# A change to a kernel

A Trainium2 kernel in Tile. Each change is traced through the code before it is run; then its result is given, and at the end why.

## The inputs

From the reference program:

~~~python
D_MODEL = 1024
BATCH = 1
SEQ = 512
DEPTH = 1
PLE_DIM = 256
CHUNK = 128
A_GROUPS = 8
A_GROUP_DIM = D_MODEL // A_GROUPS
A_WIDTH = A_GROUPS * A_GROUP_DIM
B_HEADS = 8
B_QK_DIM = 64
B_V_DIM = 2 * B_QK_DIM
B_QK_WIDTH = B_HEADS * 2 * B_QK_DIM
B_WIDTH = B_HEADS * B_V_DIM
Q_BLOCK = 128
ROPE_THETA = 10000.0
LN_EPS = 1e-5
RMS_EPS = 1e-5
DEEPNORM_ALPHA = (2 * DEPTH) ** 0.25
DEEPNORM_BETA = (8 * DEPTH) ** -0.25
IN_SIZES = (A_WIDTH, A_WIDTH, A_WIDTH, B_QK_WIDTH, B_QK_WIDTH, B_WIDTH, B_WIDTH, D_MODEL, D_MODEL)
IN_WIDTH = sum(IN_SIZES)
IN_OFFSETS = tuple(int(o) for o in np.cumsum(IN_SIZES)[:-1])
B_V_OFFSET = 3 * A_WIDTH + 2 * B_QK_WIDTH
kernel_name = "hybrid_gmlp_diffattn_gated_deepnorm"
_drawn_inputs = setup_inputs
def setup_inputs(seed: int = 0) -> dict:
    key = jax.random.key(seed)
    ks = jax.random.split(key, 24)
    f32 = jnp.float32
    nrm = lambda k, shape, scale: jax.random.normal(k, shape, f32) * scale
    x = nrm(ks[0], (BATCH, SEQ, D_MODEL), 1.0)
    p = nrm(ks[1], (DEPTH, BATCH, SEQ, PLE_DIM), 1.0)
    offset = jax.random.randint(ks[2], (BATCH, 1), 0, 1024, dtype=jnp.int32)
    positions = offset + jnp.arange(SEQ, dtype=jnp.int32)[None, :]
    w_in = nrm(ks[3], (DEPTH, D_MODEL, IN_WIDTH), D_MODEL ** -0.5)
    w_in = w_in.at[:, :, B_V_OFFSET:B_V_OFFSET + B_WIDTH].multiply(DEEPNORM_BETA)
    a_ln_g = 1.0 + nrm(ks[4], (DEPTH, A_WIDTH), 0.05)
    a_ln_b = nrm(ks[5], (DEPTH, A_WIDTH), 0.02)
    a_w_s = nrm(ks[6], (DEPTH, A_GROUPS, CHUNK, CHUNK), CHUNK ** -0.5)
    a_b_s = 1.0 + nrm(ks[7], (DEPTH, A_GROUPS, CHUNK), 0.1)
    b_lam_q1 = nrm(ks[8], (DEPTH, B_QK_DIM), 0.1)
    b_lam_k1 = nrm(ks[9], (DEPTH, B_QK_DIM), 0.1)
    b_lam_q2 = nrm(ks[10], (DEPTH, B_QK_DIM), 0.1)
    b_lam_k2 = nrm(ks[11], (DEPTH, B_QK_DIM), 0.1)
    b_subln_g = 1.0 + nrm(ks[12], (DEPTH, B_V_DIM), 0.05)
    w_branch_a = nrm(ks[13], (DEPTH, A_WIDTH, D_MODEL), A_WIDTH ** -0.5 * DEEPNORM_BETA)
    w_branch_b = nrm(ks[14], (DEPTH, B_WIDTH, D_MODEL), B_WIDTH ** -0.5 * DEEPNORM_BETA)
    w_out = nrm(ks[15], (DEPTH, D_MODEL, D_MODEL), D_MODEL ** -0.5 * DEEPNORM_BETA)
    w_ple = nrm(ks[16], (DEPTH, PLE_DIM, D_MODEL), PLE_DIM ** -0.5 * DEEPNORM_BETA)
    w_ple_gate = nrm(ks[17], (DEPTH, D_MODEL, D_MODEL), D_MODEL ** -0.5)
    ln_g = 1.0 + nrm(ks[18], (DEPTH, D_MODEL), 0.05)
    ln_b = nrm(ks[19], (DEPTH, D_MODEL), 0.02)
    return {"x": x, "p": p, "positions": positions, "w_in": w_in,
            "a_ln_g": a_ln_g, "a_ln_b": a_ln_b, "a_w_s": a_w_s, "a_b_s": a_b_s,
            "b_lam_q1": b_lam_q1, "b_lam_k1": b_lam_k1, "b_lam_q2": b_lam_q2, "b_lam_k2": b_lam_k2,
            "b_subln_g": b_subln_g, "w_branch_a": w_branch_a, "w_branch_b": w_branch_b,
            "w_out": w_out, "w_ple": w_ple, "w_ple_gate": w_ple_gate,
            "ln_g": ln_g, "ln_b": ln_b}
def setup_inputs(seed=0):
    import zlib
    import numpy as np
    out = dict(_drawn_inputs(seed))
    spreads = {}
    factors = {'a_ln_g': 36.242,
     'a_ln_b': 64.0,
     'a_b_s': 8.0,
     'b_lam_q1': 7.441,
     'b_lam_k1': 24.402,
     'b_lam_q2': 38.399,
     'b_lam_k2': 12.436,
     'b_subln_g': 21.502,
     'ln_b': 2.847}
    for name, (base, spread) in spreads.items():
        noise = np.random.default_rng([zlib.crc32(name.encode()), seed]).standard_normal(out[name].shape)
        drawn = base * np.exp(spread * noise) if base else spread * noise
        out[name] = __import__('jax').numpy.asarray(drawn.astype(out[name].dtype))
    for name, factor in factors.items():
        out[name] = (out[name] * factor).astype(out[name].dtype)
    return out
~~~

## The kernel

This version passes the check below.

~~~python
import heapq
import math
from contextlib import ExitStack
import numpy as np
import concourse.bass as bass
import concourse.tile as tile
from concourse import mybir
from concourse._compat import with_exitstack
from concourse.masks import make_identity
F32 = mybir.dt.float32
F32R = mybir.dt.float32r
BF16 = mybir.dt.bfloat16
I32 = mybir.dt.int32
AF = mybir.ActivationFunctionType
OP = mybir.AluOpType
AX = mybir.AxisListType
P = 128
D = 1024
T = 512
KT = D // P
NT = T // P
NH = 8
DK = 64
HALF = DK // 2
PLE = 256
ALPHA = 2.0 ** 0.25
LAM_INIT = 0.2
EPS = 1e-5
BIG = 1e30
WARM = 9
GATE = 6
ASK = 14
EARLY_ASK = ("k", "q", "zb")
HIGH = (2,)
LOW = (12,)
ROPE = (2, 6, 8, 14, 18)
STACK = (14, 4)
SWAP = 172
BEGIN = 14
STRETCH = 1.0
PERIOD = (13, 16, 20, 23)
COMBINE = (10, 10, 13, 11)
TURN = (23, 24, 32, 27)
VALUES = (34, 36, 41, 41)
TAIL = (2, 14, 26, 44)
NORM = (4, 50, 148, 172)
SPLITS = {"wb": ((4, 7), (13, 16)), "": ((1, 4), (8, 12))}
BEHIND = (8, 14)
GELU = 22
SILU = (20,)
SPATIAL = (222, 22)
MAKE = (2, 26, 146, 170, 290, 314, 440, 490)
TABLES = (30, 44)
TURN_K = (8, 11, 14, 17, 20, 26, 30)
TURN_Q = (36, 40, 44, 48, 54, 60, 64)
LAMBDAS = (130, 250, 334, 344)
FIRST_GATE = 168
SUMS_OF_X = (60, 66, 76, 82, 112, 118, 98, 104)
SUMS_OF_Y = (90, 120, 150, 180, 250, 268, 286, 304)
XS = (2, 8, 30, 13)
EARLY = 1
HELD = 3
CUT_YB = (2, 6)
CUT_YA = (4, 6)
GATES_B = (14, 40, 62, 126)
RESIDUE = (30, 18)
def two_pi_parts():
    rest, parts = 2.0 * math.pi, []
    for bits in (5, 1, 7, 7):
        e = math.floor(math.log2(rest)) - bits + 1
        q = math.floor(rest / 2.0 ** e) * 2.0 ** e
        parts.append(q)
        rest -= q
    parts.append(float(np.float32(rest)))
    return parts
def feature_units(off, n):
    return [("f", [off + g * P + c for c in range(P)]) for g in range(n)]
def rope_units(off, pair):
    out = []
    for a in range(2):
        first = off + 2 * pair * P + a * HALF
        out.append(("f", [first + u * DK + r for r in range(HALF) for u in range(4)]))
    return out
def token_units(off):
    return [("t", off + c * T, kk) for c in range(2) for kk in range(4)]
UA, VA, ZA, QO, KO, VO, ZB, GA, GB = (i * D for i in range(9))
QUARTERS = {"11": (0, 1), "21": (2, 3), "12": (4, 5), "22": (6, 7)}
CHAINS = (("a", "11"), ("c", "21"), ("a", "12"), ("b", "22"), ("a", "22"), ("b", "12"), ("a", "21"))
READY = ("11", "21", 0, "22", 1, 2, 3)
MAKING = ((0, "begin", "11"), (2, "begin", "22"), (0, "add", "12"), (2, "add", "12"),
          (1, "begin", 0), (1, "add", "22"), (3, "begin", 1), (3, "add", "21"))
def plan():
    units, steps, made_of = [], [], {}
    def add(name, w, us):
        for u in us:
            steps.append((name, len(units), "", None))
            units.append((w, u))
    def quad(name, w, us):
        first, last = len(units), {}
        units.extend((w, u) for u in us)
        for chain, quarter in CHAINS:
            for j in range(2):
                steps.append((name, first + QUARTERS[quarter][j], chain, last.get((chain, j))))
                last[chain, j] = len(steps) - 1
    def ready_quad(name, w, us):
        first = len(units)
        units.extend((w, u) for u in us)
        for what in READY:
            for j in range(2):
                unit = ("sum", what, j) if isinstance(what, int) else first + QUARTERS[what][j]
                steps.append((name, unit, "xy"[j], None))
        for q, us in QUARTERS.items():
            made_of[q] = [first + u for u in us]
    cols = [c for _, u in rope_units(KO, 0) + rope_units(QO, 0) for c in u]
    add("kq", "in", [("c", cols, kk) for kk in range(4)])
    add("zb", "in", feature_units(ZB, 2))
    add("ua", "in", feature_units(UA, EARLY))
    quad("v", "in", token_units(VO))
    for p in range(1, 4):
        add("k", "in", rope_units(KO, p))
        add("q", "in", rope_units(QO, p))
        add("zb", "in", feature_units(ZB + 2 * p * P, 2))
    add("ua", "in", feature_units(UA + EARLY * P, KT - EARLY))
    add("za", "in", feature_units(ZA, 8))
    quad("va", "in", token_units(VA))
    quad("ga", "in", token_units(GA))
    quad("gb", "in", token_units(GB))
    quad("pg", "pg", token_units(0))
    add("ple", "ple", [("p", 1), ("p", 0)])
    ready_quad("wb", "b", token_units(0))
    add("wa", "a", token_units(0))
    add("out", "out", token_units(0))
    return units, steps, made_of
UNITS, STEPS, MADE_OF = plan()
FOLLOWS = {step[3]: i for i, step in enumerate(STEPS) if step[3] is not None}
def pack(ws):
    out = np.empty((len(UNITS), P, 1024), np.float32)
    for i, (w, u) in enumerate(UNITS):
        a = ws[w]
        if u[0] == "f":
            cols = u[1]
            if cols[-1] - cols[0] == P - 1:
                s = a[:, cols[0]:cols[0] + P]
            else:
                s = a[:, cols]
            out[i] = s.reshape(KT, P, P).transpose(1, 0, 2).reshape(P, 1024)
        elif u[0] in "tc":
            _, c, kk = u
            s = a[2 * kk * P:(2 * kk + 2) * P]
            s = s[:, c:c + T] if u[0] == "t" else s[:, c]
            out[i] = s.reshape(2, P, T).transpose(1, 0, 2).reshape(P, 1024)
        else:
            s = a[:, u[1] * T:(u[1] + 1) * T]
            out[i] = s.reshape(2, P, T).transpose(1, 0, 2).reshape(P, 1024)
    return out
def bcast(ap, n, parts=P):
    return bass.AP(tensor=ap.tensor, offset=ap.offset, ap=[[0, parts], [1, n]])
@with_exitstack
def hybrid_layer(ctx: ExitStack, tc: tile.TileContext, a, out: bass.AP):
    nc = tc.nc
    pe, dve, act, pool, sp = nc.tensor, nc.vector, nc.scalar, nc.gpsimd, nc.sync
    ctx.enter_context(tc.manual_schedule())
    consts = ctx.enter_context(tc.tile_pool(name="consts", bufs=1))
    wraw = ctx.enter_context(tc.tile_pool(name="wraw", bufs=3))
    wsp = ctx.enter_context(tc.tile_pool(name="wsp", bufs=4))
    big = ctx.enter_context(tc.tile_pool(name="big", bufs=1))
    psum = ctx.enter_context(tc.tile_pool(name="psum", bufs=1, space=bass.MemoryType.PSUM))
    dram = ctx.enter_context(tc.tile_pool(name="dram", bufs=1, space=bass.MemoryType.DRAM))
    def pbank(tag, bufs):
        return psum.tile([P, T], F32, tag=tag, name=f"ps_{tag}", bufs=bufs)
    def pp():
        return pbank("pp", 3)
    def main_banks():
        return [pp(), pp(), pp(), pbank("tx", 1)]
    def other_banks():
        return [pbank("sc", 2), pbank("sc", 2), pbank("tr", 1), pbank("po", 1)]
    clock = [0, 0]
    agenda = []
    def later(n, fn, *args):
        clock[1] += 1
        heapq.heappush(agenda, (clock[0] + n, clock[1], fn, args))
    def product(ps, s, m, start, stop, read_within=False):
        pe.matmul(ps, s, m, start=start, stop=stop, skip_group_check=read_within)
        clock[0] += 1
        while agenda and agenda[0][0] <= clock[0]:
            _, _, fn, args = heapq.heappop(agenda)
            fn(*args)
    def flush(within=1 << 30):
        while agenda and agenda[0][0] <= clock[0] + within:
            _, _, fn, args = heapq.heappop(agenda)
            fn(*args)
    def three(ps, s_h, s_l, m_h, m_l, first, last, read_within=False):
        product(ps, s_h, m_h, first, False, read_within)
        product(ps, s_h, m_l, False, False, read_within)
        product(ps, s_l, m_h, False, last, read_within)
    W = a["w"]
    raw, split = {}, {}
    cursor = [0]
    def cut(h, l, x, alone=False):
        if alone:
            dve.tensor_copy(h, x)
        else:
            act.activation(h, x, AF.Copy)
        dve.tensor_tensor(out=l, in0=x, in1=h.bitcast(F32), op=OP.subtract)
    sums = []
    wsd = dram.tile([4, 2, P, 1024], F32, name="wsd")
    def weights(unit):
        return W[unit] if isinstance(unit, int) else wsd[unit[1], unit[2]]
    def make_sums(at):
        def step(n, what, of, j):
            source = weights(("sum", of, j) if isinstance(of, int) else MADE_OF[of][j])
            if what == "add":
                pool.dma_start(out=wsd[n, j], in_=source, accum_op=OP.add, max_dma_last_dim=4096)
            else:
                sp.dma_start(out=wsd[n, j], in_=source)
        for i, (n, what, of) in enumerate(MAKING):
            for j in range(2):
                later(at[i] + 12 * j, step, n, what, of, j)
    def load(u, pieces=1, first=sp):
        if u >= len(STEPS) or u in raw or STEPS[u][3] is not None:
            return
        _, unit, chain, _ = STEPS[u]
        if chain == "a" or chain == "x":
            if not sums:
                return
            r = sums[0]()
        else:
            r = wraw.tile([P, 1024], F32, name="wr", tag="wr")
        n = 1024 // pieces
        raw[u] = r
        for j in range(pieces):
            queue = sp if j else first
            queue.dma_start(out=r[:, j * n:(j + 1) * n], in_=weights(unit)[:, j * n:(j + 1) * n])
            yield
    def follow(u):
        if u in FOLLOWS:
            raw[FOLLOWS[u]] = raw[u]
            pool.dma_start(out=raw[u], in_=W[STEPS[FOLLOWS[u]][1]], accum_op=OP.add)
    def parts_of(u):
        h = wsp.tile([P, 1024], F32R, name="wh", tag="wh")
        l = wsp.tile([P, 1024], F32R, name="wl", tag="wl")
        split[u] = (h, l)
        return h, l
    def prep(u, pieces=1):
        if u < len(STEPS) and u not in split:
            run(load(u))
            h, l = parts_of(u)
            n = 1024 // pieces
            for j in range(pieces):
                s = slice(j * n, (j + 1) * n)
                cut(h[:, s], l[:, s], raw[u][:, s])
                yield
            follow(u)
    def spread(u, high=HIGH[0], low=LOW[0]):
        if u >= len(STEPS) or u in split:
            return
        h, l = parts_of(u)
        def high_part():
            act.activation(h, raw[u], AF.Copy)
        def low_part():
            dve.tensor_tensor(out=l, in0=raw[u], in1=h.bitcast(F32), op=OP.subtract)
            follow(u)
        later(high, high_part)
        later(low, low_part)
    def next_unit(name):
        u = cursor[0]
        assert STEPS[u][0] == name, (STEPS[u][0], name)
        cursor[0] += 1
        for g in (prep(u), prep(u + 1), prep(u + 2), load(u + 3), load(u + 4), load(u + 5)):
            run(g)
        spread(u + 3)
        if name in EARLY_ASK:
            later(ASK, lambda: run(load(u + 6)))
        return split.pop(u)
    def next_pair(name, i):
        u = cursor[0]
        assert STEPS[u][0] == name, (STEPS[u][0], name)
        cursor[0] += 2
        for j in range(4):
            assert u + j in raw, (u, j)
        run(prep(u))
        run(prep(u + 1))
        def ask(at, v, fits=lambda chain: True):
            if v < len(STEPS) and fits(STEPS[v][2]):
                later(at, lambda: run(load(v)))
        for v in range(u + 4, u + 8):
            ask(1, v, lambda chain: chain in ("x", "y"))
        within = [bool(v < len(STEPS) and STEPS[v][2]) for v in range(u, u + 6)]
        ask(1 if within[2] else 20, u + 6)
        ask(9, u + 5, lambda chain: chain != "b" and chain != "c")
        ask(12, u + 7, lambda chain: chain != "a" and (chain or within[4]))
        for j, at in enumerate(SPLITS.get(name, SPLITS[""])):
            spread(u + 2 + j, *(BEHIND if i == 5 and j and name != "wb" else at))
        return split.pop(u), split.pop(u + 1)
    def run(gen):
        for _ in gen:
            pass
    def feature_group(ps, name, mh, ml):
        h, l = next_unit(name)
        for k in range(KT):
            s = slice(k * P, (k + 1) * P)
            three(ps, h[:, s], l[:, s], mh[:, k, :], ml[:, k, :], k == 0, k == KT - 1)
    def token_chunk(banks, name, sh, sl):
        for k in range(KT):
            if k % 2 == 0:
                h, l = next_unit(name)
            m = slice((k % 2) * T, (k % 2 + 1) * T)
            for t in range(NT):
                ts = slice(t * P, (t + 1) * P)
                three(banks[t], sh[:, k, ts], sl[:, k, ts], h[:, m], l[:, m], k == 0, k == KT - 1)
    zeros = big.tile([P, T], BF16, name="zeros", tag="Y")
    dve.memset(zeros, 0.0)
    idle = pbank("po", 1)
    for _ in range(WARM):
        pe.matmul(idle, zeros[:, :P], zeros, start=True, stop=True)
    xh = big.tile([P, KT, T], F32R, name="xh", tag="X0")
    xl = big.tile([P, KT, T], F32R, name="xl", tag="X1")
    xr = big.tile([P, KT, T], F32, name="xr", tag="U")
    arrive = [load(u, 2, sp if u else act) for u in range(3)]
    next(arrive[0])
    for k in range(KT):
        sp.dma_start(out=xr[:, k, :], in_=a["xT"][k * P:(k + 1) * P, :])
        if k < 5:
            next(arrive[(k + 1) // 2])
    ident = consts.tile([P, P], F32, name="ident")
    make_identity(nc, ident)
    mask = consts.tile([P, T], F32, name="mask")
    pool.memset(mask, 0.0)
    pool.affine_select(out=mask[:, T - P:], in_=mask[:, T - P:], compare_op=OP.is_ge, fill=-BIG,
                       base=0, pattern=[[-1, P]], channel_multiplier=1)
    mhalf = consts.tile([P, 8], F32, name="mhalf")
    pool.memset(mhalf, -0.5)
    halfpi = consts.tile([P, 1], F32, name="halfpi")
    pool.memset(halfpi, math.pi / 2)
    cs = consts.tile([P, T], F32, name="cs")
    sn = consts.tile([P, T], F32, name="sn")
    invf = consts.tile([P, 1], F32, name="invf")
    g08 = consts.tile([P, 1], F32, name="g08")
    lamv = consts.tile([P, 4, DK], F32, name="lamv")
    def load_constants():
        sp.dma_start(out=g08, in_=a["subln_g"].rearrange("a p -> p a"))
        for i, n in enumerate(("q1", "k1", "q2", "k2")):
            sp.dma_start(out=lamv[:, i, :], in_=bcast(a["lam_" + n], DK))
    attn = ExitStack()
    ap_ = attn.enter_context(tc.tile_pool(name="attn", bufs=1))
    v = ap_.tile([P, NT, D], F32, name="v")
    def small(shape, name, bufs=6):
        return consts.tile(shape, F32, name=name, tag=name, bufs=bufs)
    def rope_tables():
        pos = ap_.tile([P, P], I32, name="pos", tag="m", bufs=6)
        ang = ap_.tile([P, P], F32, name="ang", tag="m", bufs=6)
        n = ap_.tile([P, P], F32, name="nn", tag="m", bufs=6)
        made = [ap_.tile([P, P], F32, name="made", tag="m", bufs=6) for _ in range(2)]
        spread_out = dram.tile([2, P, P], F32, name="tables")
        magic = 1.5 * 2.0 ** 23
        near = float(np.float32(2 * math.pi))
        def ask_positions():
            pool.dma_start(out=invf, in_=a["invf"])
            for c in range(NT):
                pool.dma_start(out=pos[c * HALF:(c + 1) * HALF, :],
                             in_=bcast(a["pos"][:, c * P:(c + 1) * P], P, HALF))
        def angles():
            dve.tensor_copy(ang, pos)
            dve.tensor_scalar(out=ang, in0=ang, scalar1=invf[:, 0:1], scalar2=None, op0=OP.mult)
        def reduce(parts):
            dve.tensor_scalar(out=n, in0=ang, scalar1=1.0 / (2 * math.pi), scalar2=magic,
                              op0=OP.mult, op1=OP.add)
            dve.tensor_scalar(out=n, in0=n, scalar1=magic, scalar2=None, op0=OP.subtract)
            for c in parts:
                dve.scalar_tensor_tensor(out=ang, in0=n, scalar=-c, in1=ang, op0=OP.mult, op1=OP.add)
        def sines():
            pi32 = float(np.float32(math.pi))
            dve.tensor_scalar(out=ang, in0=ang, scalar1=pi32, scalar2=-pi32, op0=OP.min, op1=OP.max)
            dve.scalar_tensor_tensor(out=n, in0=ang, scalar=-1.0, in1=ang, op0=OP.mult, op1=OP.max)
            act.activation(made[0], ang, AF.Sin)
            act.activation(made[1], n, AF.Sin, bias=halfpi[:, 0:1], scale=-1.0)
        def put():
            for i, t in enumerate(made):
                act.dma_start(out=spread_out[i], in_=t)
        def get():
            for i, (queue, t) in enumerate(((sp, sn), (pool, cs))):
                for u in range(4):
                    queue.dma_start(out=t[u:P:4, :].rearrange("f (c j) -> f c j", c=NT),
                                   in_=spread_out[i].rearrange("(c f) j -> f c j", c=NT))
        ask_positions()
        yield
        angles()
        reduce(two_pi_parts())
        yield
        reduce((near, float(np.float32(2 * math.pi - near))))
        sines()
        later(TABLES[0], put)
        later(TABLES[1], get)
        yield
    tables = rope_tables()
    next(tables)
    cuts = [prep(u, 2) for u in range(3)]
    for k in range(KT):
        cut(xh[:, k, :], xl[:, k, :], xr[:, k, :], k == 0)
        if k < 6:
            next(cuts[k // 2])
        if k in (4, 5):
            next(tables)
    neglam = consts.tile([P, 1], F32, name="neglam")
    lamd = consts.tile([P, 2], F32, name="lamd")
    lame = consts.tile([P, 2], F32, name="lame")
    def lam_dots():
        junk = small([P, DK], "junk", 1)
        for i in range(2):
            dve.tensor_tensor(out=junk, in0=lamv[:, 2 * i, :], in1=lamv[:, 2 * i + 1, :], op=OP.mult)
            dve.tensor_reduce(out=lamd[:, i:i + 1], in_=junk, axis=AX.X, op=OP.add)
        dve.tensor_scalar(out=g08, in0=g08, scalar1=1.0 - LAM_INIT, scalar2=None, op0=OP.mult)
    def lam_exps():
        act.activation(lame, lamd, AF.Exp)
    def lam():
        dve.tensor_tensor(out=neglam, in0=lame[:, 1:2], in1=lame[:, 0:1], op=OP.subtract)
        dve.tensor_scalar(out=neglam, in0=neglam, scalar1=-LAM_INIT, scalar2=None, op0=OP.add)
    tmp = []
    def pairs(turn):
        one, two = [pp(), pp()], [pp(), pbank("tx", 1)]
        return (one, two)[not turn], (one, two)[turn], [pbank("sc", 2) for _ in range(2)]
    def of_parts(h, l, k0, t0):
        def at(t, k):
            ts = slice(t0 + t * P, t0 + (t + 1) * P)
            return h[:, k0 + k, ts], l[:, k0 + k, ts]
        return at
    def of_sum(parts, c):
        def at(t, k):
            ts = slice(t * P, (t + 1) * P)
            return parts[0][:, c, k, ts], parts[1][:, c, k, ts]
        return at
    def operands(h, l, parts):
        s1, s2, n4, s3 = parts if callable(parts[0]) else [of_sum(parts, c) for c in range(4)]
        return (of_parts(h, l, 0, 0), of_parts(h, l, 4, 0), s1, n4, s2, s3, of_parts(h, l, 4, 2 * P))
    def quad(name, left, banks, place, done, last=None):
        X, Y, Z = banks
        kept = {}
        def keep(key, bank):
            kept[key] = tmp[0](key[0])
            act.activation(kept[key], bank, AF.Copy)
        def block(c, t, first, second, op, spare):
            z = place(c, t)
            z = spare if z is None else z
            dve.tensor_tensor(out=z, in0=first, in1=second, op=op)
            later(2, done, c, t, z, z)
        def after1(t):
            keep(("s1", t), Y[t])
        def after2(t):
            s1 = kept.pop(("s1", t))
            block(0, t, X[t], s1, OP.add, s1)
        def after5(t):
            keep(("s5", t), Z[t])
        def after6(t):
            keep(("s2", t), Y[t])
            later(2, block_of_6, t)
        def block_of_6(t):
            s2 = kept.pop(("s2", t))
            block(1, t, Z[t], s2, OP.subtract, s2)
        def after7(t):
            s5 = kept.pop(("s5", t))
            block(1, 2 + t, s5, Y[t], OP.subtract, s5)
        def after4(t):
            z = place(0, 2 + t)
            done(0, 2 + t, tmp[0]("z") if z is None else z, Y[t])
        steps = ((Y, True, after1), (X, True, after2), (Z, True, after5), (Z, False, None),
                 (Y, False, after6), (Y, False, after7), (Y, False, after4))
        for i, (bank, first, after) in enumerate(steps):
            w = next_pair(name, i)
            if i == 6 and last:
                last()
            for t in range(2):
                for k in range(4):
                    h, l = w[k // 2]
                    m = slice((k % 2) * T, (k % 2 + 1) * T)
                    three(bank[t], *left[i](t, k), h[:, m], l[:, m], first and k == 0, k == 3, True)
                if after:
                    later(1, after, t)
    ysd = dram.tile([2, 8, P, T], F32, name="ysd")
    def sums_of(source, store_to, tile_of, at, steps):
        made = {}
        def quarter(k, t):
            return source[:, k:k + 2, t * 2 * P:(t + 1) * 2 * P]
        def piece(kp, j):
            x11, x12 = quarter(2 * kp, 0), quarter(4 + 2 * kp, 0)
            x21, x22 = quarter(2 * kp, 1), quarter(4 + 2 * kp, 1)
            op, x, y = ((OP.subtract, x21, x22), (OP.subtract, made.get(0), x11),
                        (OP.add, made.get(1), x12), (OP.subtract, x11, x21))[j]
            m, h, l = (tile_of(i, j, kp) for i in range(3))
            made[j] = m
            dve.tensor_tensor(out=m, in0=x, in1=y, op=op)
            def store(i, part):
                act.dma_start(out=store_to[i, 2 * j + kp],
                              in_=part.rearrange("p a b -> p (a b)").bitcast(F32))
            def high():
                act.activation(h, m, AF.Copy)
                store(0, h)
            def low():
                dve.tensor_tensor(out=l, in0=m, in1=h.bitcast(F32), op=OP.subtract)
                later(5, store, 1, l)
            later(steps[0], high)
            later(steps[1], low)
        for i, n in enumerate(at):
            later(n, piece, i // 4, i % 4)
    stacks = {}
    def rope(name, p, banks=None, at=None, stack=STACK):
        A, B = banks or (pp(), pp())
        m, parts = [], []
        def turn(bank, table):
            m.append(ap_.tile([P, T], F32, name="m", tag="m", bufs=6))
            dve.tensor_tensor(out=m[-1], in0=bank, in1=table, op=OP.mult)
        def join():
            pool.tensor_tensor(out=m[0], in0=m[0], in1=m[3], op=OP.subtract)
            pool.tensor_tensor(out=m[2], in0=m[2], in1=m[1], op=OP.add)
        def high():
            parts.append(ap_.tile([P, 4, T], F32R, name="hl", tag="hl"))
            for j in range(2):
                act.activation(parts[0][:, j, :], m[2 * j], AF.Copy)
        def low():
            hl = parts[0]
            for j in range(2):
                pool.tensor_tensor(out=hl[:, 3 - j, :], in0=m[2 * j], in1=hl[:, j, :].bitcast(F32),
                                   op=OP.subtract)
            for hd in range(2):
                later(stack[0] + stack[1] * hd, get, hd)
        def get(hd):
            h = 2 * p + hd
            for n in ("k", "kx") if name == "k" and p else (name,):
                s = ap_.tile([P, 2, T], F32R, name=n, tag=n, bufs=3)
                stacks[n, h] = s
                for i in range(2):
                    rows = parts[0][2 * hd + i:P:4]
                    if n == "kx":
                        rows = rows[:, ::-1]
                    sp.dma_start(out=s[:, i, :].bitcast(F32), in_=rows.bitcast(F32))
            if name == "k" and p == 0:
                later(SWAP + 6 * hd, change_over, h)
        def change_over(h):
            s = ap_.tile([P, 2, T], F32R, name="kx", tag="kx", bufs=3)
            stacks["kx", h] = s
            for b in range(4):
                sp.dma_start(out=s[b:P:4].bitcast(F32), in_=stacks["k", h][3 - b:P:4].bitcast(F32))
        at = at or ROPE[:2] + ROPE
        for i, bank in enumerate((A, B)):
            if not banks:
                feature_group(bank, name, xh, xl)
            later(at[2 * i], turn, bank, cs)
            later(at[2 * i + 1], turn, bank, sn)
        for n, fn in zip(at[4:], (join, high, low)):
            later(n, fn)
    def gate_b(p, banks, at):
        for bank in banks:
            feature_group(bank, "zb", xh, xl)
        def out_of():
            for i, bank in enumerate(banks):
                act.activation(yb[0][:, 2 * p + i, :], bank, AF.Silu)
        later(at, out_of)
    def attention(p, begin, stretch=1.0):
        todo = {}
        def scores(h, i):
            n = (i + 1) * P
            q, k0, k1 = stacks["q", h], stacks["k", h], stacks["kx", h]
            sc = [pbank("sc", 2) for _ in range(2)]
            for m in range(2):
                for o, kk in enumerate((k0, k1)):
                    pe.matmul(sc[m][:, :n], q[:, m, i * P:(i + 1) * P], kk[:, m, :n],
                              start=o == 0, stop=o == 1)
            pr = [ap_.tile([P, T], F32, name=f"p{m}", tag=f"p{m}", bufs=3) for m in range(2)]
            if i == 0:
                todo["st", h] = small([P, NT, 4], "sth", 2)
            st = todo["st", h][:, i, :]
            for m in range(2):
                dve.tensor_tensor_reduce(out=pr[m][:, :n], in0=sc[m][:, :n], in1=mask[:, T - n:],
                                         scale=-(DK ** -0.5), scalar=3e38, op0=OP.add, op1=OP.min,
                                         accum_out=st[:, m:m + 1])
                if m == 0:
                    dve.tensor_scalar(out=st[:, 0:1], in0=st[:, 0:1], scalar1=-math.log(T),
                                      scalar2=None, op0=OP.add)
                act.activation(pr[m][:, :n], pr[m][:, :n], AF.Exp, bias=st[:, m:m + 1], scale=-1.0,
                               accum_out=st[:, 2 + m:3 + m])
            todo[h, i] = pr, st
        def combine(h, i):
            n = (i + 1) * P
            pr, st = todo[h, i]
            r1 = small([P, 1], "r1")
            dve.reciprocal(out=r1, in_=st[:, 3:4])
            rho = small([P, 1], "rho")
            dve.tensor_scalar(out=rho, in0=r1, scalar1=st[:, 2:3], scalar2=neglam[:, 0:1],
                              op0=OP.mult, op1=OP.mult)
            dve.scalar_tensor_tensor(out=pr[0][:, :n], in0=pr[1][:, :n], scalar=rho[:, 0:1],
                                     in1=pr[0][:, :n], op0=OP.mult, op1=OP.add)
            todo[h, i] = pr[0]
        def transposes(h, i):
            n = (i + 1) * P
            ad = todo[h, i]
            tr = pbank("tr", 1)
            for j in range(i + 1):
                pe.transpose(tr[:, j * P:(j + 1) * P], ad[:, j * P:(j + 1) * P], ident)
            at = ap_.tile([P, T], F32, name="at", tag="at", bufs=2)
            act.activation(at[:, :n], tr[:, :n], AF.Copy)
            todo[h, i] = at
        def values(h, i):
            at = todo.pop((h, i))
            if i == 0:
                todo["po", h] = pbank("po", 1)
            po = todo["po", h]
            for j in range(i + 1):
                pe.matmul(po[:, i * P:(i + 1) * P], at[:, j * P:(j + 1) * P],
                          v[:, j, h * P:(h + 1) * P], start=j == 0, stop=j == i)
        def squares(h):
            po = todo.pop(("po", h))
            r0 = small([P, NT], "r0h", 2)
            dve.reciprocal(out=r0, in_=todo.pop(("st", h))[:, :, 2])
            on = ap_.tile([P, NT, P], F32, name="on", tag="on")
            dve.tensor_tensor(out=on, in0=po.rearrange("p (i d) -> p i d", i=NT),
                              in1=r0[:, :, None].to_broadcast([P, NT, P]), op=OP.mult)
            dve.tensor_scalar(out=on, in0=on, scalar1=2.0 ** 64, scalar2=-2.0 ** 64, op0=OP.min, op1=OP.max)
            sq = ap_.tile([P, NT, P], F32, name="sq", tag="at", bufs=2)
            act.activation(sq, on, AF.Square, scale=2.0 ** -8)
            todo["sq", h] = on, sq
        def norm(h):
            on, sq = todo["sq", h]
            ss = small([P, NT], "ss", 2)
            f = small([P, NT], "f", 2)
            ok = small([P, NT], "ok", 2)
            dve.tensor_reduce(out=ss, in_=sq, axis=AX.X, op=OP.add)
            dve.tensor_scalar(out=ok, in0=ss, scalar1=2.0 ** 112, scalar2=None, op0=OP.is_lt)
            dve.tensor_scalar(out=ss, in0=ss, scalar1=2.0 ** 112, scalar2=2.0 ** 16 / P,
                              op0=OP.min, op1=OP.mult)
            dve.tensor_scalar(out=ss, in0=ss, scalar1=EPS, scalar2=None, op0=OP.add)
            pool.tensor_tensor(out=f, in0=ss, in1=mhalf[:, :NT], op=OP.pow)
            pool.tensor_tensor(out=f, in0=f, in1=ok, op=OP.mult)
            todo["f", h] = f
        def scale(h):
            on, _ = todo["sq", h]
            f = todo.pop(("f", h))
            pool.tensor_tensor(out=on, in0=on, in1=f[:, :, None].to_broadcast([P, NT, P]), op=OP.mult)
        def turned(h):
            on, _ = todo.pop(("sq", h))
            tr = pbank("tx" if h < NH - 1 else "tr", 1)
            for i in range(NT):
                pe.transpose(tr[:, i * P:(i + 1) * P], on[:, i, :], ident)
            z = yb[0][:, h, :]
            dve.scalar_tensor_tensor(out=z, in0=tr, scalar=g08[:, 0:1], in1=z, op0=OP.mult, op1=OP.mult)
        at = begin
        for hd in range(2):
            h = 2 * p + hd
            for i in range(NT):
                n = round(at)
                later(n, scores, h, i)
                later(n + COMBINE[i], combine, h, i)
                later(n + TURN[i], transposes, h, i)
                later(n + VALUES[i], values, h, i)
                at += PERIOD[i] * stretch
            n += VALUES[NT - 1]
            for d, fn in zip(TAIL, (squares, norm, scale, turned)):
                later(n + d, fn, h)
    later(LAMBDAS[0], load_constants)
    for n, fn in zip(LAMBDAS[1:], (lam_dots, lam_exps, lam)):
        later(n, fn)
    xsy = big.tile([P, 2, 2, 4, 2 * P], F32R, name="xsy", tag="Y")
    pieces = {}
    def sums_of_x(at, steps):
        raws = {}
        def quarter(k, t):
            return xr[:, k:k + 2, t * 2 * P:(t + 1) * 2 * P]
        def place(j, kp, part):
            if j % 2 == 0:
                return xsy[:, j // 2, part, 2 * kp:2 * kp + 2, :]
            i = 4 * (j // 2) + 2 * kp + part
            tag, bufs = (("p0", 3), ("p1", 3), ("at", 2))[i // 3]
            pieces[j, kp, part] = ap_.tile([P, 2, 2 * P], F32R, name="piece", tag=tag, bufs=bufs)
            return pieces[j, kp, part]
        def piece(j, kp):
            if kp == 0 and j < 2:
                raws[j] = ap_.tile([P, 2, 2, 2 * P], F32, name="raw", tag="kq"[j], bufs=3)
            x11, x12 = quarter(2 * kp, 0), quarter(4 + 2 * kp, 0)
            x21, x22 = quarter(2 * kp, 1), quarter(4 + 2 * kp, 1)
            m, other = (raws[i][:, kp] if i in raws else None for i in ((0, 1), (1, 0), (1, 0), (0, 1))[j])
            op, x, y = ((OP.subtract, x21, x22), (OP.subtract, other, x11),
                        (OP.add, m, x12), (OP.subtract, x11, x21))[j]
            dve.tensor_tensor(out=m, in0=x, in1=y, op=op)
            h, l = place(j, kp, 0), place(j, kp, 1)
            def high():
                act.activation(h, m, AF.Copy)
            def low():
                dve.tensor_tensor(out=l, in0=m, in1=h.bitcast(F32), op=OP.subtract)
            later(steps[0], high)
            later(steps[1], low)
        for i, n in enumerate(at):
            later(n, piece, i // 2, i % 2)
    def of_piece(j):
        def at(t, k):
            ts = slice(t * P, (t + 1) * P)
            if j % 2 == 0:
                return tuple(xsy[:, j // 2, part, k, ts] for part in range(2))
            return tuple(pieces[j, k // 2, part][:, k % 2, ts] for part in range(2))
        return at
    sums[:] = [lambda: ap_.tile([P, 1024], F32, name="wa", tag="kx", bufs=3)]
    sums_of_x(SUMS_OF_X, (4, 9))
    first_kq = main_banks()
    for k in range(KT):
        if k % 2 == 0:
            h, l = next_unit("kq")
        for i, bank in enumerate(first_kq):
            s = slice((k % 2) * T + i * P, (k % 2) * T + (i + 1) * P)
            three(bank, h[:, s], l[:, s], xh[:, k, :], xl[:, k, :], k == 0, k == KT - 1)
    rope("k", 0, first_kq[:2], TURN_K)
    rope("q", 0, first_kq[2:], TURN_Q)
    gate_b(0, (pbank("tr", 1), pbank("po", 1)), FIRST_GATE)
    ua = big.tile([P, KT, T], F32, name="ua", tag="U")
    def ua_out(g, bank):
        act.activation(ua[:, g, :], bank, AF.Copy)
    def ua_groups(groups):
        for g in groups:
            bank = pp()
            feature_group(bank, "ua", xh, xl)
            later(2, ua_out, g, bank)
    ua_groups(range(EARLY))
    def load_first_sums(name):
        u = min(u for u in range(len(STEPS)) if STEPS[u][0] == name)
        for j in range(2):
            run(load(u + j))
    yb = []
    def place_yb():
        yb.append(big.tile([P, NH, T], F32, name="yb", tag="Y"))
    def place_v(c, t):
        return v[:, t, c * T:(c + 1) * T]
    def v_done(c, t, z, source):
        if source is not z:
            act.activation(z, source, AF.Copy)
    tmp.append(lambda name: ap_.tile([P, T], F32, name=name, tag="m", bufs=6))
    later(FIRST_GATE - 24 * EARLY - 1, place_yb)
    quad("v", operands(xh, xl, [of_piece(j) for j in range(4)]),
         ([pp(), pp()], [pbank("sc", 2) for _ in range(2)], [pp(), pbank("tx", 1)]), place_v, v_done)
    sums.clear()
    make_sums(MAKE)
    for p in range(1, 4):
        attention(p - 1, BEGIN)
        rope("k", p)
        rope("q", p)
        gate_b(p, (pp(), pp()), GATE)
    attention(3, BEGIN, STRETCH)
    parts_of_y = []
    def of_rope(i, j, kp):
        if kp:
            return post.tile([P, 2, 2 * P], F32R if i else F32, name=f"s{i}", tag="t", bufs=6)
        if i == 0:
            return ap_.tile([P, 2, 2 * P], F32, name="sm", tag="m", bufs=6)
        if not parts_of_y:
            parts_of_y.append(ap_.tile([P, 4, 2, 2 * P], F32R, name="hl", tag="hl"))
        return parts_of_y[0][:, j % 2 * 2 + i - 1]
    sums_of(yb[0], ysd, of_rope, SUMS_OF_Y, (10, 18))
    ua_groups(range(EARLY, KT))
    def ua_gelu(g):
        act.activation(ua[:, g, :], ua[:, g, :], AF.Gelu)
    def za_groups(groups, tile_of):
        def gate_a(g, bank):
            sz = tile_of()
            def silu(source):
                act.activation(sz, source, AF.Silu)
                later(4, times)
            def times():
                dve.tensor_tensor(out=ua[:, g, :], in0=ua[:, g, :], in1=sz, op=OP.mult)
            if g < len(SILU):
                act.activation(sz, bank, AF.Copy)
                later(SILU[g], silu, sz)
            else:
                silu(bank)
        for g in groups:
            bank = pp()
            feature_group(bank, "za", xh, xl)
            later(2, gate_a, g, bank)
    for g in range(KT):
        later(GELU + 2 * g, ua_gelu, g)
    za_groups(range(HELD), lambda: ap_.tile([P, T], F32, name="sz", tag="m", bufs=6))
    flush(8)
    attn.close()
    post = ctx.enter_context(tc.tile_pool(name="post", bufs=1))
    sums[:] = [lambda: post.tile([P, 1024], F32, name="wa", tag="wa", bufs=3)]
    tmp[0] = lambda name: post.tile([P, T], F32, name=name, tag="t", bufs=6)
    def sum_tiles():
        return [post.tile([P, 4, 4, 2 * P], F32R, name=n, tag=tag) for n, tag in (("xsh", "P0"), ("xsl", "P1"))]
    xs = sum_tiles()
    of_x = operands(xh, xl, xs)
    load_first_sums("va")
    def load_sum(parts, source, c):
        for i, part in enumerate(parts):
            sp.dma_start(out=part[:, c].rearrange("p (e a) t -> p e (a t)", e=2).bitcast(F32),
                         in_=source[i, 2 * c:2 * c + 2].rearrange("e p t -> p e t"))
    def sums_again(at, steps):
        x = {}
        def ask(kp):
            if kp:
                two = post.tile([P, 2, 2, T], F32, name="xt", tag="R")
                x[kp] = two[:, 0], two[:, 1]
            else:
                x[kp] = [post.tile([P, 2, T], F32, name="xt", tag=tag) for tag in "gb"]
            for i in range(2):
                k = 4 * i + 2 * kp
                sp.dma_start(out=x[kp][i], in_=a["xT"][k * P:(k + 2) * P, :].rearrange("(k p) t -> p k t", p=P))
        def piece(kp, j):
            x11, x12, x21, x22 = (x[kp][i][:, :, t * 2 * P:(t + 1) * 2 * P] for t in range(2) for i in range(2))
            c, m, op, first, second = ((0, x22, OP.subtract, x21, x22), (3, x21, OP.subtract, x11, x21),
                                       (1, x11, OP.subtract, x22, x11), (2, x12, OP.add, x11, x12))[j]
            h, l = (part[:, c, 2 * kp:2 * kp + 2, :] for part in xs)
            dve.tensor_tensor(out=m, in0=first, in1=second, op=op)
            later(steps[0], lambda: act.activation(h, m, AF.Copy))
            later(steps[1], lambda: dve.tensor_tensor(out=l, in0=m, in1=h.bitcast(F32), op=OP.subtract))
        for kp in range(2):
            later(at[0] + at[1] * kp, ask, kp)
            for j in range(4):
                later(at[2] + at[3] * (4 * kp + j), piece, kp, j)
    sums_again(XS, (5, 10))
    va = post.tile([P, NT, D], F32, name="va", tag="V")
    ga_t = post.tile([P, D], F32, name="ga_t", tag="g")
    ba_t = post.tile([P, D], F32, name="ba_t", tag="b")
    aux = post.tile([P, 2, 8, P], F32, name="aux", tag="R")
    wsT, bst = aux[:, 0], aux[:, 1]
    def mask_ws():
        pool.affine_select(out=wsT, in_=wsT, compare_op=OP.is_ge, fill=0.0, base=0,
                           pattern=[[0, 8], [1, P]], channel_multiplier=-1)
    later(190, sp.dma_start, wsT, a["wsT"])
    later(215, sp.dma_start, ga_t, bcast(a["a_ln_g"], D))
    later(240, sp.dma_start, ba_t, bcast(a["a_ln_b"], D))
    later(265, sp.dma_start, bst.rearrange("p g t -> p (g t)"), bcast(a["a_b_s"], D))
    later(290, mask_ws)
    za_groups(range(HELD, KT), lambda: tmp[0]("sz"))
    def rstd_of(st):
        mv = small([P, 2], "mv")
        dve.bn_aggr(out=mv, in_=st)
        dve.tensor_scalar(out=mv[:, 1:2], in0=mv[:, 1:2], scalar1=EPS, scalar2=None, op0=OP.add)
        rs = small([P, 1], "rs")
        pool.tensor_tensor(out=rs, in0=mv[:, 1:2], in1=mhalf[:, 0:1], op=OP.pow)
        return mv, rs
    def va_done(c, t, z, source):
        act.activation(z, source, AF.Gelu)
    def va_norm(t):
        st = small([P, 2, 6], "vst", 4)
        z = va[:, t, :]
        for c in range(2):
            dve.bn_stats(out=st[:, c, :], in_=va[:, t, c * T:(c + 1) * T])
        mv, rs = rstd_of(st)
        def centre():
            dve.scalar_tensor_tensor(out=z, in0=z, scalar=mv[:, 0:1], in1=ga_t,
                                     op0=OP.subtract, op1=OP.mult)
        def shift():
            dve.scalar_tensor_tensor(out=z, in0=z, scalar=rs[:, 0:1], in1=ba_t,
                                     op0=OP.mult, op1=OP.add)
        later(8, centre)
        later(16, shift)
    def spatial(g):
        sa = pbank("tr" if g % 2 else "po", 1)
        for t in range(NT):
            pe.matmul(sa[:, t * P:(t + 1) * P], va[:, t, g * P:(g + 1) * P], wsT[:, g, :],
                      start=True, stop=True)
        def gated():
            y = ua[:, g, :]
            y2 = tmp[0]("y")
            dve.tensor_tensor(out=y2.rearrange("p (n t) -> p n t", n=NT),
                              in0=sa.rearrange("p (n t) -> p n t", n=NT),
                              in1=bst[:, None, g, :].to_broadcast([P, NT, P]), op=OP.add)
            dve.tensor_tensor(out=y, in0=y, in1=y2, op=OP.mult)
        later(4, gated)
    quad("va", of_x, pairs(True), lambda c, t: va[:, t, c * T:(c + 1) * T], va_done)
    for t in range(NT):
        later(NORM[t], va_norm, t)
    for g in range(KT):
        later(SPATIAL[0] + SPATIAL[1] * g, spatial, g)
    gates = {n: dram.tile([NT, 2, P, T], F32, name=f"gate_{n}") for n in ("ga", "gb")}
    def gate_done(name):
        def done(c, t, z, source):
            act.activation(z, source, AF.Sigmoid)
            sp.dma_start(out=gates[name][t, c], in_=z)
        return done
    quad("ga", of_x, pairs(False), lambda c, t: None, gate_done("ga"))
    quad("gb", of_x, pairs(True), lambda c, t: None, gate_done("gb"))
    phl = []
    def load_p():
        phl.append(post.tile([P, 2, 2, T], F32R, name="phl", tag="R"))
        for k in range(2):
            pt = tmp[0]("pt")
            sp.dma_start(out=pt, in_=a["pT"][k * P:(k + 1) * P, :])
            later(40 + 12 * k, cut, phl[0][:, 0, k, :], phl[0][:, 1, k, :], pt)
    later(64, load_p)
    base = post.tile([P, NT, D], F32, name="base", tag="V")
    def embedding_gate(c, t, z, source):
        act.activation(z, source, AF.Sigmoid)
    quad("pg", of_x, pairs(False), lambda c, t: base[:, t, c * T:(c + 1) * T], embedding_gate)
    gate = {}
    def load_gate(name, c, t):
        gate[name, c, t] = tmp[0]("gate")
        sp.dma_start(out=gate[name, c, t], in_=gates[name][t, c])
    def embed(c, t, bank):
        z = base[:, t, c * T:(c + 1) * T]
        dve.tensor_tensor(out=z, in0=bank, in1=z, op=OP.mult)
    def residue(c, t):
        z = base[:, t, c * T:(c + 1) * T]
        x = tmp[0]("x")
        sp.dma_start(out=x, in_=a["x"][t * P:(t + 1) * P, c * T:(c + 1) * T])
        later(20, lambda: dve.scalar_tensor_tensor(out=z, in0=x, scalar=ALPHA, in1=z,
                                                   op0=OP.mult, op1=OP.add))
    ybh = big.tile([P, KT, T], F32R, name="ybh", tag="X0")
    ybl = big.tile([P, KT, T], F32R, name="ybl", tag="X1")
    ys = sum_tiles()
    def cut_yb(g, half):
        ts = slice(half * 2 * P, (half + 1) * 2 * P)
        cut(ybh[:, g, ts], ybl[:, g, ts], yb[0][:, g, ts])
    tx = pbank("tx", 1)
    banks = other_banks(), [tx, pp(), pp(), pp()]
    for i, (g, half) in enumerate([(g, 0) for g in range(KT)] + [(g, 1) for g in range(4, KT)]):
        later(CUT_YB[0] + CUT_YB[1] * i, cut_yb, g, half)
    for i, c in enumerate((0, 2, 1, 3)):
        later(4 + 22 * i, load_sum, ys, ysd, c)
    for c in (1, 0):
        h, l = next_unit("ple")
        for t in range(NT):
            ts = slice(t * P, (t + 1) * P)
            for k in range(2):
                m = slice(k * T, (k + 1) * T)
                three(banks[c][t], phl[0][:, 0, k, ts], phl[0][:, 1, k, ts], h[:, m], l[:, m], k == 0, k == 1)
            later(1, embed, c, t, banks[c][t])
    ya = []
    def cut_ya(g):
        cut(ya[0][:, g, :], ya[1][:, g, :], ua[:, g, :])
    def begin_ya():
        ya.extend(post.tile([P, KT, T], F32R, name=n, tag=tag) for n, tag in (("yah", "P0"), ("yal", "P1")))
        for g in range(KT):
            later(CUT_YA[0] + CUT_YA[1] * g, cut_ya, g)
    mb = []
    def place_b(c, t):
        if not mb:
            mb.append(big.tile([P, NT, D], F32, name="mb", tag="Y"))
        return mb[0][:, t, c * T:(c + 1) * T]
    def mb_done(c, t, z, source):
        dve.tensor_tensor(out=z, in0=source, in1=gate.pop(("gb", c, t)), op=OP.mult)
    def load_gates_b(c, t, tag):
        two = post.tile([P, 2, T], F32, name="two", tag=tag)
        gate["gb", c, t], gate["gb", c, t + 1] = two[:, 0, :], two[:, 1, :]
        sp.dma_start(out=two, in_=gates["gb"][t:t + 2, c].rearrange("t p n -> p t n"))
    for i, (c, t) in enumerate(((0, 0), (1, 0), (1, 2), (0, 2))):
        later(GATES_B[i], load_gates_b, c, t, "gb"[i % 2])
    quad("wb", operands(ybh, ybl, ys), pairs(True), place_b, mb_done, begin_ya)
    for i in range(8):
        later(RESIDUE[0] + RESIDUE[1] * i, residue, i % 2, i // 2)
    lg = post.tile([P, D], F32, name="lg", tag="g")
    lb = post.tile([P, D], F32, name="lb", tag="b")
    later(100, sp.dma_start, lg, bcast(a["ln_g"], D))
    later(130, sp.dma_start, lb, bcast(a["ln_b"], D))
    mh = big.tile([P, KT, T], F32R, name="mh", tag="X0")
    ml = big.tile([P, KT, T], F32R, name="ml", tag="X1")
    def merge(c, t, bank):
        m = gate.pop(("ga", c, t))
        dve.tensor_tensor(out=m, in0=bank, in1=m, op=OP.mult)
        dve.tensor_tensor(out=m, in0=m, in1=mb[0][:, t, c * T:(c + 1) * T], op=OP.add)
        later(12, merge_turn, c, t, m)
    def merge_turn(c, t, m):
        bank = pp() if c else pbank("sc", 2)
        for j in range(4):
            pe.transpose(bank[:, j * P:(j + 1) * P], m[:, j * P:(j + 1) * P], ident)
        at = slice(4 * c, 4 * c + 4), slice(t * P, (t + 1) * P)
        turned = bank.rearrange("p (j t) -> p j t", j=4)
        act.activation(mh[:, at[0], at[1]], turned, AF.Copy)
        dve.tensor_tensor(out=ml[:, at[0], at[1]], in0=turned, in1=mh[:, at[0], at[1]].bitcast(F32),
                          op=OP.subtract)
    for c in range(2):
        banks = main_banks() if c else other_banks()
        for t in range(NT):
            later(64 + 6 * t, load_gate, "ga", c, t)
        token_chunk(banks, "wa", ya[0], ya[1])
        for t in range(NT):
            later(2 + 6 * t, merge, c, t, banks[t])
    zst = [small([P, 2 if t < NT - 1 else 3, 6], "vst", 4) for t in range(NT)]
    def residual(t, piece, n, bank):
        z = base[:, t, piece * n:(piece + 1) * n]
        dve.tensor_tensor(out=z, in0=bank, in1=z, op=OP.add)
        dve.bn_stats(out=zst[t][:, piece if n == T else piece - 1, :], in_=z)
    def last_norm(t, cuts):
        mv, rs = rstd_of(zst[t])
        for c in cuts:
            z = base[:, t, c]
            dve.scalar_tensor_tensor(out=z, in0=z, scalar=mv[:, 0:1], in1=lg[:, c],
                                     op0=OP.subtract, op1=OP.mult)
        for c in cuts:
            z = base[:, t, c]
            dve.scalar_tensor_tensor(out=z, in0=z, scalar=rs[:, 0:1], in1=lb[:, c], op0=OP.mult, op1=OP.add)
            sp.dma_start(out=out[t * P:(t + 1) * P, c], in_=z)
    banks = other_banks()
    token_chunk(banks, "out", mh, ml)
    for t in range(NT):
        later(2 + 6 * t, residual, t, 0, T, banks[t])
    units = []
    for t in range(NT):
        ts = slice(t * P, (t + 1) * P)
        n = T if t < NT - 1 else T // 2
        for j in range(T // n):
            bank = pp()
            for k in range(KT):
                if len(units) <= k // 2:
                    units.append(next_unit("out"))
                h, l = units[k // 2]
                m = slice((k % 2) * T + j * n, (k % 2) * T + (j + 1) * n)
                three(bank[:, :n], mh[:, k, ts], ml[:, k, ts], h[:, m], l[:, m], k == 0, k == KT - 1)
            later(1, residual, t, T // n + j, n, bank[:, :n])
        later(1, last_norm, t, [slice(0, D)] if t < NT - 1 else [slice(0, T), slice(T, D)])
    flush()
def kernel(**inputs):
    import concourse.bacc as _bacc
    from concourse.bass_utils import run_bass_kernel_spmd as _run
    i = {k: np.asarray(v) for k, v in inputs.items()}
    inv_freq = np.power(10000.0, -np.arange(0, DK, 2) / DK).astype(np.float32)
    host = {
        "w": pack({"in": i["w_in"][0], "a": i["w_branch_a"][0], "b": i["w_branch_b"][0],
                   "out": i["w_out"][0], "ple": i["w_ple"][0], "pg": i["w_ple_gate"][0]}),
        "x": i["x"][0],
        "xT": i["x"][0].T,
        "pT": i["p"][0, 0].T,
        "pos": i["positions"],
        "invf": np.tile(inv_freq, 4)[:, None],
        "a_ln_g": i["a_ln_g"],
        "a_ln_b": i["a_ln_b"],
        "wsT": i["a_w_s"][0].transpose(2, 0, 1),
        "a_b_s": i["a_b_s"][0].reshape(1, D),
        "lam_q1": i["b_lam_q1"],
        "lam_k1": i["b_lam_k1"],
        "lam_q2": i["b_lam_q2"],
        "lam_k2": i["b_lam_k2"],
        "subln_g": i["b_subln_g"],
        "ln_g": i["ln_g"],
        "ln_b": i["ln_b"],
    }
    nc = _bacc.Bacc("TRN2", target_bir_lowering=False, num_devices=1)
    arrays, args = {}, {}
    for name, v in host.items():
        arr = np.ascontiguousarray(v)
        arrays[f"in_{name}"] = arr
        args[name] = nc.dram_tensor(f"in_{name}", arr.shape, mybir.dt.from_np(arr.dtype),
                                    kind="ExternalInput").ap()
    out = nc.dram_tensor("out_0", (T, D), F32, kind="ExternalOutput").ap()
    with tile.TileContext(nc) as tc:
        hybrid_layer(tc, args, out)
    r = _run(nc, [arrays], core_ids=[0])
    return r.results[0]["out_0"].reshape(1, T, D)
~~~

## The check

Each version is built for the chip and then run in the instruction-level simulator with its race detector on. The run must end, and the outputs must be finite and agree with the reference within bounds. A version can fail by a data race, a semaphore race, a deadlock, NaN or inf, wrong values, a read of memory that it has not written, or a refusal by the build. The simulator fills memory that was never written with NaN and refuses most reads of bytes that still belong to an earlier tile. Tile gives a tile its slot at its first write; tiles of one tag take their slots in the order in which the code first writes them, while other ready work may be reordered; a deadlock over slots is found when the kernel is built.

## Change 1, to the kernel above

~~~diff
--- before.py
+++ after.py
@@ -35,7 +35,7 @@
 LOW = (12,)
 ROPE = (2, 6, 8, 14, 18)
 STACK = (14, 4)
-SWAP = 172
+SWAP = 148
 BEGIN = 14
 STRETCH = 1.0
 PERIOD = (13, 16, 20, 23)
@@ -51,15 +51,15 @@
 SPATIAL = (222, 22)
 MAKE = (2, 26, 146, 170, 290, 314, 440, 490)
 TABLES = (30, 44)
-TURN_K = (8, 11, 14, 17, 20, 26, 30)
-TURN_Q = (36, 40, 44, 48, 54, 60, 64)
-LAMBDAS = (130, 250, 334, 344)
+TURN_K = (3, 6, 9, 12, 16, 24, 28)
+TURN_Q = (18, 21, 30, 33, 38, 62, 66)
+LAMBDAS = (130, 250, 308, 318)
 FIRST_GATE = 168
-SUMS_OF_X = (60, 66, 76, 82, 112, 118, 98, 104)
+SUMS_OF_X = (60, 66, 126, 134, 150, 158, 174, 182)
 SUMS_OF_Y = (90, 120, 150, 180, 250, 268, 286, 304)
-XS = (2, 8, 30, 13)
-EARLY = 1
-HELD = 3
+XS = (2, 8, 22, 14)
+EARLY = 0
+HELD = 2
 CUT_YB = (2, 6)
 CUT_YA = (4, 6)
 GATES_B = (14, 40, 62, 126)
~~~

### Trace

1. The diff, hunk by hunk.
- `SWAP` 172→148: the DMA `change_over` into tag "kx" (bufs=3) comes earlier.
- `TURN_K`, `TURN_Q`: earlier rope steps on `first_kq` (three "pp" banks, "tx"), tags "m" (bufs=6), "hl" (bufs=1), "k", "q".
- `LAMBDAS`: `lam_exps`, `lam` move to 308, 318; tiles `lame`, `neglam`.
- `SUMS_OF_X`: pieces 2 to 7 later; they read `xr` (tag "U") and write `xsy` (tag "Y"), "k"/"q" raws, "p0", "p1", "at".
- `XS`: pieces of `sums_again` at 22+14i; `xs`, tags "g", "b", "R".
- `EARLY` 1→0: no "ua" group before quad "v"; moves the first write of `ua` (tag "U").
- `HELD` 3→2: one fewer "za" group before `attn.close()`.

2. The clock. Each `three` is 3 ticks. The kq loop is 8×4×3 = 96 ticks, so the ropes are scheduled from clock 96. `gate_b(0)` is 2×24, ending at 144. With `EARLY = 0` quad "v" starts at 144 (formerly 168); each step is 24 ticks, so step i starts at 144+24i and the quad ends at 312. Each p-trip is 144 ticks: 312, 456, 600, ending 744.

3. Are the PSUM banks read before quad "v" reuses them? `first_kq` holds pp, pp, pp, tx. K turns fall at 99, 102, 105, 108; q turns at 114, 117 (third pp), 126, 129 (tx). The quad's banks are X=[pp, pp], Y=sc, Z=[pp, tx]. X is first written at 169, Z at 193. All reads are emitted by 129, well ahead of these writes.

4. Tag "m" with 6 slots. The tables' tiles are released by `put` at 30. K takes 4 tiles (99 to 108); `join` at 112 frees m[3] and m[1]. Q tiles at 114 and 117 make 2+2 live, at most 6. K `high` 120 and `low` 124 free the rest. Q tiles at 126, 129; join 134; q m[0], m[2] stay until `low` at 162. Quad keeps s1 at 157 and 169: at most four live. No slot is wanted without an earlier release.

5. Tag "hl", one slot. K `high` at 120; `low` at 124 schedules `get` at 124+14 = 138 and 142, the last readers. Q `high` at 96+62 = 158 comes after 142. Q `low` 162, gets 176 and 180. The next hl is rope("k",1) at 360+14 = 374. Each write follows the previous tile's last read.

6. Are the sums of x ready when quad "v" reads them? Index i gives j = i//2, kp = i%2; low part at +9. j=0: 60, 66 (lows 69, 75); j=1: 126, 134 (135, 143); j=2: 150, 158 (159, 167); j=3: 174, 182 (183, 191). `operands` returns (h0, h4, s1, n4, s2, s3, h4'), with s1=j0, s2=j1, n4=j2, s3=j3. s1 is used at step 2 (192), n4 at step 3 (216), s2 at step 4 (240), s3 at step 5 (264). Every part is written before its read. Chain order: j=1 reads raws[0], j=2 rewrites raws[1] after j=1's low (135<150, 143<158), j=3 rewrites raws[0]; the order is unchanged. Tags p0, p1, at take 3, 3, 2 pieces, equal to their slots, last read by 288, before scores at 326.

7. Tags "k" and "q", 3 slots. "k": raw0 at 60, stacks at 138 and 142: three live; raw0 is last read at 191; the next k stack arrives near 392. "q": raw1 at 126, last read 167; stacks 176, 180. Counts fit.

8. Tag "Y", one slot: can `yb` take it while `xsy` is still read? `later(FIRST_GATE - 24 * EARLY - 1, place_yb)` is scheduled at 144, giving 311. `out_of` is at 144+168 = 312 and reads `yb[0]`, so the list is filled one tick before. `xsy` is last read in step 3, ending 240. The banks "tr" and "po" are held to 312; the first transpose is at 312+14+23 = 349. Closed by the last read of `xsy`, ending 240, ahead of the first write of `yb` at 312.

9. Tag "U". `xr` is last read at piece 182. With `EARLY = 0`, `ua` is first written at about 744+26. A late piece is therefore harmless, where an early `ua_out` would have clashed. `feature_units(UA, 0)` is empty and `feature_units(UA + 0, 8)` covers all eight groups; `ua_groups(range(EARLY, KT))` matches.

10. Tag "kx": do three slots suffice? Step indices: kq 0–3, zb 4–5, v from 6 in pairs a11 (6,7), c21, a12 (10,11, following 6,7), b22, a22 (14,15), b12, a21 (18,19). Units 6 and 7 are "wa" tiles in "kx". `next_unit` for u=1 (clock 24) loads up to 6, u=2 (48) loads 7; `sums` is set before the loop. Unit 18 and 19 are cut by `spread` in step i=5 (starts 264): j=0 low at 268, j=1 uses `BEHIND` low at 278. `change_over` falls at 138+148 = 286 and 142+148+6 = 296. Both follow 278, and both precede scores at 326 and 312+14+72 = 398.

11. Prefetch at the entry to `next_pair`: `assert u + j in raw`. At u=6 it needs 6, 7, 8, 9. The last `next_unit` (u=5) loads 8, 9; unit 10 returns early as a follower and is set by `follow(6)` at prep(6), run at u=4 or by `spread`. Unit 11 is set by `follow(7)` at prep(7), u=5. The "zb" ask: u=4 asks unit 10 (follower, returns), u=5 asks 11 (returns). Formerly the last unit was "ua" with the same reach of u+5, so no extra "wr" tile. "wr" live: 8, 9, then unit 12 asked at +1 (`within[2]`), three slots. `spread(8)` from u=5 lows at 132, freeing one. The assertion holds.

12. `neglam`. Constants load at 130, dots at 250, exp 308, `lam` 318; the first `combine` is at 326+10 = 336. Written first.

13. `HELD = 2`. `ua_groups` runs 744 to 936; attention(3): h=7 starts at 744+14+72 = 830, i=3 at 879, values 920, tail 922, 934, 946, `turned` 964. `SUMS_OF_Y` at 744+n: kp=1 pieces start at 994. These use `post`, opened at 936+48 = 984, so it exists. The kp=1 piece reads yb groups 2,3,6,7, complete at 964. kp=0 last piece 924, high 934, low 942, store 947, all before the close. Gelu runs 958 to 972. `gate_a(0)` at 962, silu at 982, `times` 986; `gate_a(1)` at 986 spawns `times` at 988: `flush(8)` covers up to 992 and runs all three. Nothing of `ap_` remains on the agenda. With the old values the close fell at 24+... 1008 and pieces at 994 would seem to precede `post`; the old 7 groups from 768 end at 936 too, close 1008, pieces at 768+250 = 1018, so the passing code is consistent.

14. `XS`. From 984: asks at +2, +10; pieces at 22+14i, last at 120, low 130. The asks precede the pieces. Tag "R" is next written at 190, "g" 215, "b" 240. Six za groups take 144 ticks, then quad "va" first reads `xs` at step 2, +192. Tag "t" holds sz and the s tiles: pieces at +10, 28, 46, 64, three tiles each; m0 lives until j=1 at +28, m1 until +46; h stored at +10, l at +23. At +28 the new m joins m0, h0 (read by the low at +28) and l0 (stored +33), with sz briefly: at most six with earlier releases.

15. Weighing. No certain fault was found. The riskiest accesses are the "kx" rewrite at 286, closed by the `BEHIND` low at 278, and the close of `attn`, closed by `flush(8)`. A slot deadlock in tag "t" or "wr" remains a small possibility. The forecast is a pass.

Verdict before the run: it passes the check (chance of passing: 77 in 100).

### Result

The version passed the check.

## Why change 1 passed

A near version deadlocked:

~~~text
DeadlockException: Deadlock detected!
Tile ua_452 (needed by I-504, InstActivation from kernel.py::712) is waiting for a slot of tag 'U' of pool 'big' (bufs=1); all of that tag's slots are held by xr_89.
Tile wr_672 (needed by I-673, InstDMACopy from kernel.py::233) is waiting for a slot of tag 'wr' (without tag= or offset=, a tile's tag is its name) of pool 'wraw' (bufs=3); all of that tag's slots are held by wr_373, wr_501, wr_524.
If the tiles on a line above must be live at the same time, raise bufs= for their tag or give some of them another tag.
  line 1039, in kernel: with tile.TileContext(nc) as tc:
~~~

From that version to this one:

~~~diff
--- before.py
+++ after.py
@@ -36,5 +36,5 @@
 ROPE = (2, 6, 8, 14, 18)
 STACK = (14, 4)
-SWAP = 172
+SWAP = 148
 BEGIN = 14
 STRETCH = 1.0
@@ -54,11 +54,11 @@
 TURN_K = (3, 6, 9, 12, 16, 24, 28)
 TURN_Q = (18, 21, 30, 33, 38, 62, 66)
-LAMBDAS = (130, 250, 334, 344)
+LAMBDAS = (130, 250, 308, 318)
 FIRST_GATE = 168
-SUMS_OF_X = (60, 66, 132, 140, 160, 168, 184, 192)
+SUMS_OF_X = (60, 66, 126, 134, 150, 158, 174, 182)
 SUMS_OF_Y = (90, 120, 150, 180, 250, 268, 286, 304)
 XS = (2, 8, 22, 14)
-EARLY = 1
-HELD = 3
+EARLY = 0
+HELD = 2
 CUT_YB = (2, 6)
 CUT_YA = (4, 6)
~~~

The weak place is tag "U" in pool `big` (bufs=1), shared by `xr` and `ua`. The rule comes from the code and the message: a tile takes its slot at its first write, so the last read of `xr` must not depend on work stuck behind `ua_out`.

The change moves the last `SUMS_OF_X` piece, which reads `xr`, from 118 to 182. `EARLY = 0` keeps this right: `ua_groups(range(EARLY))` is empty, and `ua` is first written at 744+24+2 = 770. In the original kernel `ua_out` fell at 96+48+24+2 = 170, protected because the last piece came at 118.

The near version has `EARLY = 1` with pieces at 184 and 192, after 170. Its message matches: `ua_452` waits for tag 'U', held by `xr_89`.

The message names no cycle. The likely one: `high` of the piece at 168 (tick 172) sits behind `ua_out` on ScalarE; its `low` (177) waits for it on VectorE, ahead of the pieces at 184 and 192. `tc.manual_schedule()` in the kernel makes both engines issue their instructions in the order written. The `wr_672` wait is likely a consequence. That build gave no program. This version on a chip: not run.

The trace in hindsight. Step 9 decided it: last read of `xr` at 182, first write of `ua` at 770. Step 15 ranked the "kx" rewrite and the close of `attn` as riskiest and omitted tag "U", where the near version deadlocked.

Step 11 has two false statements, neither affecting the outcome. "The last `next_unit` (u=5) loads 8, 9": unit 8 is loaded at u=3, unit 9 at u=4. "`follow(7)` at prep(7), u=5": `spread(7)` at u=4 already fills `split`, so `follow(7)` runs in `low_part` at 96+12 = 108.

Three smaller slips also left the outcome alone. Step 1 calls the rope steps earlier, but the last two entries of `TURN_Q` move later (60 to 62, 64 to 66). Step 6 says "the order is unchanged", but j=3 (98, 104) formerly came before j=2 (112, 118) and now follows it; the two write different raws, so the swap is harmless. Step 15 credits the low at 278 for the "kx" write at 286, but only units 6 and 7 hold that tag by then, so the third slot is free.

The build and the pass settle the doubt about a slot deadlock in tags "t" and "wr".

To carry over. When a change retimes readers of a tile whose tag has one slot, compare the tick of its last read with the tick of the next tile's first write under that tag. If the write is emitted first, check whether the late readers depend on work queued behind it on the same engine.
